# A change to a kernel

A Trainium2 kernel in raw Bass. Each change is traced through the code before it is run; then its result is given, and at the end why.

## The inputs

From the reference program:

~~~python
D_MODEL = 1024
BATCH = 1
SEQ = 1024
DEPTH = 1
N_ATTN_HEADS = 8
ATTN_HEAD_DIM = 64
N_KV_GROUPS = 2
Q_LORA_RANK = 256
N_IDX_HEADS = 8
IDX_HEAD_DIM = 64
TOPK_MAX = 256
Q_BLOCK = 128
N_BUCKETS = 32
MAX_DISTANCE = 128
N_REC_HEADS = 4
REC_HEAD_DIM = 128
CHUNK = 64
FFN_HIDDEN = -(-8 * D_MODEL // (3 * 256)) * 256
ATTN_WIDTH = N_ATTN_HEADS * ATTN_HEAD_DIM
KV_WIDTH = N_KV_GROUPS * ATTN_HEAD_DIM
IDX_Q_WIDTH = N_IDX_HEADS * IDX_HEAD_DIM
REC_WIDTH = N_REC_HEADS * REC_HEAD_DIM
IN_SPLITS = [Q_LORA_RANK, KV_WIDTH, KV_WIDTH, IDX_HEAD_DIM, N_IDX_HEADS,
             REC_WIDTH, REC_WIDTH, REC_WIDTH, REC_WIDTH, 2 * D_MODEL]
IN_WIDTH = sum(IN_SPLITS)
IN_POINTS = [int(p) for p in np.cumsum(IN_SPLITS)[:-1]]
EPS = 1e-6
kernel_name = "hybrid_dsa_hgrn2_gated_block"
_drawn_inputs = setup_inputs
def setup_inputs(seed: int = 0) -> dict:
    key = jax.random.key(seed)
    ks = jax.random.split(key, 20)
    f32 = jnp.float32
    def w(k, shape, fan_in):
        return jax.random.normal(k, shape, f32) * (fan_in ** -0.5)
    def gain(k, shape):
        return 1.0 + 0.02 * jax.random.normal(k, shape, f32)
    return {
        "x": jax.random.normal(ks[0], (BATCH, SEQ, D_MODEL), f32),
        "c": jax.random.normal(ks[1], (BATCH, D_MODEL), f32),
        "w_ada": w(ks[2], (DEPTH, D_MODEL, 6 * D_MODEL), D_MODEL),
        "b_ada": 0.02 * jax.random.normal(ks[3], (DEPTH, 6 * D_MODEL), f32),
        "norm1_w": gain(ks[4], (DEPTH, D_MODEL)),
        "w_in": w(ks[5], (DEPTH, D_MODEL, IN_WIDTH), D_MODEL),
        "q_norm_w": gain(ks[6], (DEPTH, Q_LORA_RANK)),
        "w_uq": w(ks[7], (DEPTH, Q_LORA_RANK, ATTN_WIDTH), Q_LORA_RANK),
        "w_uq_idx": w(ks[8], (DEPTH, Q_LORA_RANK, IDX_Q_WIDTH), Q_LORA_RANK),
        "rel_bias": 0.5 * jax.random.normal(ks[9], (N_BUCKETS, N_ATTN_HEADS), f32),
        "lb_logits": 0.5 * jax.random.normal(ks[10], (DEPTH + 1, REC_WIDTH), f32),
        "rec_norm_w": gain(ks[11], (DEPTH, REC_HEAD_DIM)),
        "w_branch_attn": w(ks[12], (DEPTH, ATTN_WIDTH, D_MODEL), ATTN_WIDTH),
        "w_branch_rec": w(ks[13], (DEPTH, REC_WIDTH, D_MODEL), REC_WIDTH),
        "w_out": w(ks[14], (DEPTH, D_MODEL, D_MODEL), D_MODEL),
        "norm2_w": gain(ks[15], (DEPTH, D_MODEL)),
        "w_ffn_gate": w(ks[16], (DEPTH, D_MODEL, FFN_HIDDEN), D_MODEL),
        "w_ffn_up": w(ks[17], (DEPTH, D_MODEL, FFN_HIDDEN), D_MODEL),
        "w_ffn_down": w(ks[18], (DEPTH, FFN_HIDDEN, D_MODEL), FFN_HIDDEN),
        "final_norm_w": gain(ks[19], (D_MODEL,)),
    }
def setup_inputs(seed=0):
    import zlib
    import numpy as np
    out = dict(_drawn_inputs(seed))
    spreads = {}
    factors = {'norm1_w': 5.87,
     'q_norm_w': 8.0,
     'lb_logits': 5.801,
     'rec_norm_w': 8.0,
     'norm2_w': 15.811,
     'final_norm_w': 7.777,
     'rel_bias': 6.254}
    for name, (base, spread) in spreads.items():
        noise = np.random.default_rng([zlib.crc32(name.encode()), seed]).standard_normal(out[name].shape)
        drawn = base * np.exp(spread * noise) if base else spread * noise
        out[name] = __import__('jax').numpy.asarray(drawn.astype(out[name].dtype))
    for name, factor in factors.items():
        out[name] = (out[name] * factor).astype(out[name].dtype)
    return out
~~~

## The kernel

This version passes the check below. Parts that the changes do not touch are left out, as marked.

~~~python
import math
from contextlib import ExitStack
import numpy as np
import concourse.bass as bass
from concourse import mybir
F32 = mybir.dt.float32
F32R = mybir.dt.float32r
I32 = mybir.dt.int32
U8 = mybir.dt.uint8
BF16 = mybir.dt.bfloat16
ALU = mybir.AluOpType
ACT = mybir.ActivationFunctionType
AX = mybir.AxisListType
P = 128
SEQ = 1024
D = 1024
KD = D // P
NT = SEQ // P
HALF = 512
NH = 8
HD = 64
# ... lines 22 to 28 left out
FF = 2816
KF = FF // P
# ... lines 31 to 38 left out
        self.order, self.src, self.dst, self.slot, self.full, self.free = [], {}, {}, {}, {}, {}
        self.fills, self.last = [0] * slots, [(None, None)] * slots
    def add(self, name, slot, src, dst, done, over=None):
        self.order.append(name)
        self.src[name], self.dst[name], self.slot[name] = src, dst, slot
        self.fills[slot] += len(dst) if isinstance(dst, list) else 1
        self.full[name] = 16 * self.fills[slot]
# ... lines 46 to 58 left out
def build(nc, ctx, T):
    def sb(name, shape, dt=F32):
        return ctx.enter_context(nc.sbuf_tensor(name, shape, dt))
    def sem(name):
        return ctx.enter_context(nc.semaphore(name))
    arena = sb("arena", [P, 47616])
    arena_base = nc.sbuf_base - 4 * 47616
    def rounded(name, off, *dims):
        return nc.alloc_sbuf_tensor_at(name, [P, *dims], F32R, offset=arena_base + 4 * off)
    def own(name, off, *dims):
        return nc.alloc_sbuf_tensor_at(name, [P, *dims], F32, offset=arena_base + 4 * off)[:]
    def at(off, *dims):
        n = 1
        for d in dims:
            n *= d
        ap = arena[:, off:off + n]
        if len(dims) == 2:
            ap = ap.rearrange("p (a b) -> p a b", a=dims[0])
        if len(dims) == 3:
            ap = ap.rearrange("p (a b c) -> p a b c", a=dims[0], b=dims[1])
        return ap
    A0, B0, C0, D0, E0, F0, G0, H0 = 0, 8192, 12288, 16384, 20480, 25088, 29184, 43520
# ... lines 81 to 93 left out
    cqT = at(G0 + 2048, 2, SEQ)
# ... lines 95 to 123 left out
    raw = own("raw", H0, 4, SEQ)
    w_hi = [rounded(f"w_hi{i}", o, SEQ) for i, o in enumerate((22528, 40960))]
    w_lo = [rounded(f"w_lo{i}", o + SEQ, SEQ) for i, o in enumerate((22528, 40960))]
    spill = [at(D0 + 2048 + HALF * i, HALF) for i in range(2)]
    spill_q = [at(G0 + 8192 + HALF * i, HALF) for i in range(2)]
    gate_in = [own(f"gate_in{i}", F0 + 2048 * i, 2, SEQ) for i in range(2)]
    y_tmp = own("y_tmp", G0 + 8192, 2, SEQ)
    mixT = own("mixT", B0, KD * SEQ)
    x1 = own("x1", A0, NT, D)
    mix_hi = [rounded(f"mix_hi{i}", D0 + 1024 * i, HALF) for i in range(2)]
# ... lines 134 to 151 stand in the diff
    c_act = sb("c_act", [P, KD])
    c_wide = sb("c_wide", [P, KD, P])
    mod = sb("mod", [P, 32])
    pick = sb("pick", [P, 1])
    gain1 = sb("gain1", [P, KD])
    gain2 = sb("gain2", [P, KD])
# ... lines 158 to 172 left out
    e_hi = [nc.alloc_sbuf_tensor_at(f"e_hi{i}", [P, SEQ], F32R, offset=o) for i, o in enumerate(early_at)]
    e_lo = [nc.alloc_sbuf_tensor_at(f"e_lo{i}", [P, SEQ], F32R, offset=o + 4 * SEQ) for i, o in enumerate(early_at)]
    brow = sb("brow", [NH, 384])
    rb_sb = sb("rb_sb", [NB, NH])
    bk_sb = at(E0 + 1024, 384)[0:NB, :]
# ... lines 178 to 183 stand in the diff
    far_max = sb("far_max", [P, 2])
    pp = [ctx.enter_context(nc.psum_tensor(f"pp{i}", [P, 1024], F32)) for i in range(4)]
    bank = [pp[i // 2][:, (i % 2) * 512:(i % 2) * 512 + 512] for i in range(8)]
    bias_d = nc.dram_tensor("bias_rows", [NH, 384], F32, kind="Internal").ap()
    x1_d = nc.dram_tensor("x1_rows", [SEQ, D], F32, kind="Internal").ap().rearrange("(t p) d -> t p d", p=P)
    q_d = nc.dram_tensor("queries_t", [4 * P, SEQ], F32, kind="Internal").ap()
# ... lines 190 to 195 stand in the diff
        return w[:, c0:c0 + n].rearrange("(k p) c -> p k c", p=P)
    w_in = T["w_in"][0]
# ... lines 198 to 216 left out
    pj_full = sem("pj_full")
# ... lines 218 to 262 left out
    qi_full = sem("qi_full")
# ... lines 264 to 297 left out
    raw_full = [sem(f"raw_full{i}") for i in range(4)]
    hi_ready = sem("hi_ready")
    lo_ready = sem("lo_ready")
    w_used = sem("w_used")
    st_hi = sem("st_hi")
    st_lo = sem("st_lo")
# ... lines 304 to 307 left out
    res_full = sem("res_full")
    res_gated = sem("res_gated")
    x1_ready = sem("x1_ready")
    x1_stored = [sem(f"x1_stored{i}") for i in range(2)]
    sq4_done = sem("sq4_done")
    xn2_ready = sem("xn2_ready")
    t2_full = sem("t2_full")
# ... lines 315 to 322 stand in the diff
    dn_gated = sem("dn_gated")
# ... lines 324 to 342 left out
    ADA_COLS = [0, D, HALF, D + HALF]
# ... lines 344 to 359 left out
    def plan_rows(name, cols):
        for q in range(4):
            rows = w_in[2 * q * P:2 * (q + 1) * P, :].rearrange("(k p) c -> p k c", p=P)
# ... lines 363 to 400 left out
        return ring_buf[:, s].rearrange("p k c -> p (k c)"), e_hi[e % 2][:, :], e_lo[e % 2][:, :]
# ... lines 402 to 408 stand in the diff
        return 32 * (n // 4 + 1) if n < KD else 16 * (KD // 4) + 16 * (n // 4 + 1)
    def split_hi(act, n, i=0, per=0):
        act.wait_ge(raw_full[n % 4], i * (4 * per) + raw_count(n))
        if n >= 2:
            act.wait_ge(w_used, i * per + (n - 1))
        act.activation(w_hi[n % 2][:, :], raw[:, n % 4, :], ACT.Copy).then_inc(hi_ready, 1)
    def split_lo(dve, n, i=0, per=0):
        dve.wait_ge(hi_ready, i * per + (n + 1))
        dve.tensor_tensor(w_lo[n % 2][:, :], raw[:, n % 4, :], w_hi[n % 2][:, :].bitcast(F32), ALU.subtract).then_inc(lo_ready, 1)
    def split_product(out, pairs, start=True, stop=True):
        for k, (ah, al, bh, bl) in enumerate(pairs):
            nc.tensor.matmul(out, ah, bh, start=start and k == 0, stop=False)
# ... lines 421 to 426 stand in the diff
    REC_TILES += [("gate", q, j) for q in (2, 3) for j in range(4)]
# ... lines 428 to 434 left out
    ORDER = list(reversed(range(NT)))
# ... lines 436 to 442 left out
    def _(sp):
        rows = [
# ... lines 445 to 459 left out
        def load(name):
            for signal, value in ring.free[name]:
                sp.wait_ge(signal, value)
            dst, src = ring.dst[name], ring.src[name]
# ... lines 464 to 468 left out
        def ada_columns(j):
            for q in range(4):
                src = w_ada[2 * q * P:2 * (q + 1) * P, ADA_COLS[j]:ADA_COLS[j] + HALF].rearrange("(k p) c -> p k c", p=P)
# ... lines 472 to 494 left out
        for i, part in enumerate((2, 5)):
# ... lines 496 to 540 left out
        def out_tile(i):
            n = S_WO + i
            raw_free(n)
            sp.dma_start(raw[:, n % 4, :], wo[:, i % KD, :]).then_inc(raw_full[n % 4], 16)
# ... lines 545 to 549 left out
        sp.wait_ge(w_used, KD)
        for t in range(NT):
            sp.dma_start(x1[:, t, :], x_d[t]).then_inc(x_loaded[t], 16)
        for i in range(4, 2 * KD):
            out_tile(i)
# ... lines 555 to 579 stand in the diff
        sp.dma_start(fin_row, T["final_norm_w"].rearrange("(o d) -> o d", o=1).broadcast_to([P, D])).then_inc(fin_loaded, 16)
        with sp.Fori(2, DN_LOOP) as i:
            down_steps(0, range(2, 6), i)
        down_steps(1, range(2))
        with sp.Fori(0, DN_LOOP) as i:
            down_steps(1, range(2, 6), i)
# ... lines 586 to 590 left out
    def _(pool):
# ... lines 592 to 680 left out
        for i, (b, h) in enumerate(ITEMS):
# ... lines 682 to 684 left out
            pool.tensor_tensor(near[i % 2][:, 0:n], bias8[:, h, 256 - n:256], W[b][:, P * (b + 1) - n:P * (b + 1)],
                               ALU.add).then_inc(near_ready, 1)
        for t in range(NT):
# ... lines 688 to 693 stand in the diff
            pool.tensor_tensor(x1b[:, t, :], x1b[:, t, :], res2_tmp[t % 2], ALU.add).then_inc(x2_ready, 1)
# ... lines 695 to 700 left out
    def _(act):
# ... lines 702 to 710 left out
        def split_to(last):
            while hi_done[0] <= last:
                e = hi_done[0]
                name = E_NAMES[e]
                raw_tile, hi, _ = split_views(name)
# ... lines 716 to 760 left out
        for hf in range(2):
# ... lines 762 to 766 left out
        for hf in range(2):
# ... lines 768 to 793 left out
        for hf in range(2):
# ... lines 795 to 894 left out
        for hf in range(2):
# ... lines 896 to 976 left out
        def stationary_hi(st, src):
            hi = mix_hi if st < ST_DN else hid_hi
            act.activation(hi[st % 2][:, :], src, ACT.Copy).then_inc(st_hi, 1)
        def square(t):
            act.wait_ge(x1_ready, t + 1)
            if t:
                act.wait_ge(sq4_done, t)
            act.activation(sq_tmp, x1[:, t, :], ACT.Square, accum_out=ss[:, t:t + 1]).then_inc(sq4_done, 1)
            act.dma_start(x1_d[t], x1[:, t, :]).then_inc(x1_stored[t // 4], 16)
        def root(hf):
            act.wait_ge(mean_ready, hf + 5)
            act.activation(rstd[:, 4 * hf:4 * hf + 4], ss[:, 8 + 4 * hf:12 + 4 * hf], ACT.Sqrt).then_inc(root_ready, 1)
        for i in range(2 * KD):
            th, k = divmod(i, KD)
            if i == 13:
                for t in range(4):
                    square(t)
            if i == 14:
                root(0)
# ... lines 996 to 1034 stand in the diff
                if t:
                    act.wait_ge(sq5_done, t)
# ... lines 1037 to 1042 stand in the diff
        down_steps(1, range(2))
        with act.Fori(0, 3) as i:
            down_steps(1, range(2, 6), i)
        final_sums(0)
        with act.Fori(3, DN_LOOP) as i:
            down_steps(1, range(2, 6), i)
        final_sums(1)
    @block.tensor
# ... lines 1051 to 1057 stand in the diff
        def turn4(dst, tiles):
            for c, a in enumerate(tiles):
                last = pe.transpose(dst[:, c * P:(c + 1) * P], a, ident[:, :])
            return last
# ... lines 1062 to 1094 left out
        def key_part(name, b0, ks):
            e = E[name]
            pe.wait_ge(e_lo_ready, e + 1)
            for k in ks:
                pe.wait_ge(hT_lo_first, k + 1)
                pe.wait_ge(hT_lo_second, k + 1)
                for hf in range(2):
                    cols = slice(hf * HALF, (hf + 1) * HALF)
# ... lines 1103 to 1116 left out
        def token_major(n, name, width):
            for q in range(4):
# ... lines 1119 to 1121 left out
                for t in range(NT):
                    cols = slice(t * P, (t + 1) * P)
# ... lines 1124 to 1132 left out
        def one_tile(name, g0):
            e = E[name]
            pe.wait_ge(e_lo_ready, e + 1)
            for hf in range(2):
# ... lines 1137 to 1143 left out
                cols = slice(hf * HALF, (hf + 1) * HALF)
                split_product(bank[g % 2], [(e_hi[e % 2][:, k * P:(k + 1) * P], e_lo[e % 2][:, k * P:(k + 1) * P],
                                             hT_hi[:, k, cols], hT_lo[:, k, cols]) for k in range(KD)]).then_inc(pj_full, 1)
        one_tile(("rf", 0), G_RF0)
        pe.wait_ge(cqn_ready, 1)
        for n in range(4):
            kk, hf = divmod(n, 2)
            turn4(bank[2 + n], [cq_tok[:, 4 * hf + t, kk * P:(kk + 1) * P] for t in range(4)]).then_inc(cqt_full, 1)
        use("uqi")
        w_qi = ring_uq[ring.slot["uqi"]]
        pe.wait_ge(cqt_free, 4)
        for m in range(4):
# ... lines 1156 to 1162 stand in the diff
        def query_half(x):
# ... lines 1164 to 1170 stand in the diff
                pe.wait_ge(pj_free, G_RF0 + 2)
            if p >= 2:
# ... lines 1173 to 1186 left out
        def half(x):
            name, hf = REC_TILES[x // 2], x % 2
            e, g = E[name], G_GATE[0] + x
            cols = slice(hf * HALF, (hf + 1) * HALF)
# ... lines 1191 to 1216 left out
        def rec_first(h):
# ... lines 1218 to 1224 left out
            for k in range(2):
                turn4(bank[2 + k], [zT[nz % 2][:, c * P:(c + 1) * P] for c in range(4 * k, 4 * k + 4)]).then_inc(kl_full, 1)
# ... lines 1227 to 1232 left out
        def rec_last(h):
            pe.wait_ge(lv_free, LV * h + LV)
            pe.wait_ge(state_ready, h + 1)
            for k in range(2):
                for c in range(4 * k, 4 * k + 4):
# ... lines 1238 to 1244 stand in the diff
        for i in range(16):
            last = pe.matmul(bank[2][:, i:i + 1], ada_acc[i // 8][:, i % 8 * P:(i % 8 + 1) * P], vrows[:, 0:1], start=True, stop=True)
# ... lines 1247 to 1312 left out
        def turn(i):
            b, h = ITEMS[i]
            pe.wait_ge(p_ready, i + 1)
            for k in range((b + 4) // 4):
# ... lines 1317 to 1324 left out
                turn4(out, [p_buf[i % 2][:, c * P:(c + 1) * P] for c in range(4 * k, min(4 * k + 4, b + 1))]).then_inc(pt_full, 1)
        def weigh(i):
# ... lines 1327 to 1329 left out
                pe.wait_ge(pt_free2, i + 1)
# ... lines 1331 to 1337 stand in the diff
            turn4(bank[b % 2], [attn_tok[:, m * P:(m + 1) * P] for m in range(4)]).then_inc(at_full, 1)
# ... lines 1339 to 1356 left out
        for m in range(KD):
            pe.wait_ge(lo_ready, m + 1)
            if m >= 2:
                pe.wait_ge(y_gated, m - 1)
            for r, (hi, lo) in enumerate(((attn_hi, attn_lo), (rec_hi, rec_lo))):
                for hf in range(2):
                    cols = slice(hf * HALF, (hf + 1) * HALF)
                    w = [slice((4 * r + k) * P, (4 * r + k + 1) * P) for k in range(4)]
# ... lines 1365 to 1378 stand in the diff
                    last.then_inc(full, 1)
        pe.wait_ge(y_gated, KD)
        for i in range(2 * KD):
# ... lines 1382 to 1428 stand in the diff
                down_steps(th, range(2, 6), i)
            down_steps(th, range(KF - 4, KF))
    @block.vector
    def _(dve):
# ... lines 1433 to 1763 left out
        def stationary_lo(st, src, i=0):
            hi, lo = (mix_hi, mix_lo) if st < ST_DN else (hid_hi, hid_lo)
            dve.wait_ge(st_hi, i * 4 + (st + 1))
            dve.tensor_tensor(lo[st % 2][:, :], src, hi[st % 2][:, :].bitcast(F32), ALU.subtract).then_inc(st_lo, 1)
# ... lines 1768 to 1777 left out
        def norm2(hf):
            dve.wait_ge(sq4_done, 4 * hf + 4)
            dve.tensor_scalar(ss[:, 8 + 4 * hf:12 + 4 * hf], ss[:, 4 * hf:4 * hf + 4], 1.0 / D, EPS, ALU.mult, ALU.add).then_inc(mean_ready, 1)
            dve.wait_ge(root_ready, hf + 5)
            link(dve.reciprocal(rstd[:, 8 + 4 * hf:12 + 4 * hf], rstd[:, 4 * hf:4 * hf + 4]))
            if hf == 0:
                dve.wait_ge(x1_stored[0], 16 * 4)
            for t in range(4 * hf, 4 * hf + 4):
                dve.tensor_scalar(xn2[t], x1[:, t, :], rstd[:, 8 + t:9 + t], None, ALU.mult).then_inc(xn2_ready, 1)
        for i in range(2 * KD):
            th, k = divmod(i, KD)
# ... lines 1789 to 1794 left out
            if i == KD + 1:
                gate_res(2)
# ... lines 1797 to 1846 stand in the diff
        def final_norm(hf):
            dve.wait_ge(sq5_done, 4 * hf + 4)
            dve.tensor_scalar(ss[:, 24 + 4 * hf:28 + 4 * hf], ss[:, 16 + 4 * hf:20 + 4 * hf], 1.0 / D, EPS, ALU.mult, ALU.add).then_inc(mean_ready, 1)
            dve.wait_ge(root_ready, hf + 7)
            link(dve.reciprocal(rstd[:, 24 + 4 * hf:28 + 4 * hf], rstd[:, 16 + 4 * hf:20 + 4 * hf]))
            for t in range(4 * hf, 4 * hf + 4):
                dve.scalar_tensor_tensor(x1b[:, t, :], x1b[:, t, :], rstd[:, 24 + t:25 + t], fin_row, ALU.mult, ALU.mult).then_inc(y_ready, 1)
# ... lines 1854 to 1903 left out
~~~

## The check

Each version is built for the chip and then run in the instruction-level simulator with its race detector on. The run must end, and the outputs must be finite and agree with the reference within bounds. A version can fail by a data race, a semaphore race, a deadlock, NaN or inf, wrong values, a read of memory that it has not written, or a refusal by the build. The simulator fills memory that was never written with NaN and refuses most reads of bytes that still belong to an earlier tile.

## Change 1, to the kernel above

~~~diff
--- before.py
+++ after.py
@@ -134,18 +134,27 @@
     mix_lo = [rounded(f"mix_lo{i}", D0 + 1024 * i + HALF, HALF) for i in range(2)]
     res_tmp = [own(f"res_tmp{i}", D0 + 2048 + 1024 * i, D) for i in range(2)]
     sq_tmp = own("sq_tmp", D0 + 4096, D)
-    h2_hi, h2_lo = rounded("h2_hi", 24576, KD, SEQ), rounded("h2_lo", 32768, KD, SEQ)
-    xn2 = [x1[:, t, :] for t in range(4)] + [own(f"xn2_{t}", B0 + D * t, D) for t in range(4)]
-    h2_tmp = [own(f"h2_tmp{i}", D0 + HALF * i, HALF) for i in range(2)]
-    hidT = own("hidT", A0, KF * SEQ)
+    COMBO = {2: 24576, 4: 28672, 1: 0, 3: 4096, 5: 8192, 7: 12288, 6: 16384}
+    cb_hi = {q: rounded(f"cb_hi{q}", o, 4, HALF) for q, o in COMBO.items()}
+    cb_lo = {q: rounded(f"cb_lo{q}", o + 2048, 4, HALF) for q, o in COMBO.items()}
+    cb_sum = {q: own(f"cb_sum{q}", o + 2048, 4, HALF) for q, o in COMBO.items()}
+    h2_part = [[own(f"h2_part{f}{t}", 32768 + 2048 * (f + 2 * t), 4, HALF) for t in range(2)] for f in range(2)]
+    xn2 = [x1[:, t, :] for t in range(4)] + [own(f"xn2_{t}", B0 + D * t, D) for t in range(4, NT)]
+    wp_at = [22528, 23552, 40960, 41984]
+    wp_hi = [rounded(f"wp_hi{i}", o, HALF) for i, o in enumerate(wp_at)]
+    wp_lo = [rounded(f"wp_lo{i}", o + HALF, HALF) for i, o in enumerate(wp_at)]
+    wp_sum = [own(f"wp_sum{i}", o + HALF, HALF) for i, o in enumerate(wp_at)]
+    stage = [own(f"stage{j}", 36864 + SEQ * j, SEQ) for j in range(2)]
+    hid_in = [own(f"hid_in{i}", 34816 + HALF * i, HALF) for i in range(4)]
     x1b = own("x1b", 24576, NT, D)
     hid_hi = [rounded(f"hid_hi{i}", 32768 + 1024 * i, HALF) for i in range(2)]
     hid_lo = [rounded(f"hid_lo{i}", 32768 + 1024 * i + HALF, HALF) for i in range(2)]
-    res2_tmp = [own(f"res2_tmp{i}", 34816 + 1024 * i, D) for i in range(2)]
+    res2_tmp = [own(f"res2_tmp{i}", 1024 * i, D) for i in range(2)]
     fin_row = own("fin_row", 36864, D)
     sq2_tmp = own("sq2_tmp", 37888, D)
     ring_buf = at(H0, 4, 8, P)
     ring_uq = [at(H0 + 1024 * i, 2, 512) for i in range(4)]
+    part_at = {(0, 2): at(22016, HALF), (0, 5): at(43008, HALF), (1, 5): at(20480, HALF), (1, 1): at(20992, HALF)}
     ident = sb("ident", [P, P])
     vrows = sb("vrows", [P, P])
     vcol = sb("vcol", [P, V_END])
@@ -178,6 +187,7 @@
     silu_buf = [bias8.rearrange("p h j -> p (h j)")[:, HALF * i:HALF * (i + 1)] for i in range(4)]
     g1_row = c_wide.rearrange("p k c -> p (k c)")
     g2_row = scan_gate[:, :]
+    part_at[(0, 1)], part_at[(1, 2)] = g1_row[:, 0:HALF], g1_row[:, HALF:D]
     nmax = sb("nmax", [P, 16])
     rsum = sb("rsum", [P, 16])
     rinv = sb("rinv", [P, 8])
@@ -190,6 +200,7 @@
     rg_d = nc.dram_tensor("rec_gate", [SEQ, RW], F32, kind="Internal").ap()
     g2_d = nc.dram_tensor("gate2_row", [1, D], F32, kind="Internal").ap()
     gates_d = nc.dram_tensor("gates_t", [2 * D, SEQ], F32, kind="Internal").ap()
+    hid_d = nc.dram_tensor("hidden_t", [FF, SEQ], F32, kind="Internal").ap()
     x_d = T["x"][0].rearrange("(t p) d -> t p d", p=P)
     out_d = T["out"][0].rearrange("(t p) d -> t p d", p=P)
     def wtile(w, c0, n=P):
@@ -315,8 +326,13 @@
     t2_read = sem("t2_read")
     h2_hi_ready = sem("h2_hi_ready")
     h2_ready = sem("h2_ready")
-    g_full = sem("g_full")
-    up_full = sem("up_full")
+    sum_ready = sem("sum_ready")
+    part_copied = sem("part_copied")
+    mixed = sem("mixed")
+    combined = sem("combined")
+    hid_stored = sem("hid_stored")
+    h2_sum_pool = sem("h2_sum_pool")
+    h2_sum_dve = sem("h2_sum_dve")
     silu_ready = sem("silu_ready")
     hid_ready = sem("hid_ready")
     dn_full = sem("dn_full")
@@ -402,7 +418,6 @@
     SCORED = list(range(TOPK // P, NT))
     S_WO = KD
     S_FF = S_WO + 2 * KD
-    S_DN = S_FF + 2 * KF
     ST_DN = 2 * KD
     DN_LOOP = (KF - 2) // 4
     def raw_count(n):
@@ -421,6 +436,50 @@
             nc.tensor.matmul(out, ah, bl, start=False, stop=False)
             last = nc.tensor.matmul(out, al, bh, start=False, stop=stop and k == len(pairs) - 1)
         return last
+    FF_PAIRS = KF // 2
+    FIRST = [(m, q) for q in (2, 4, 5, 1, 3, 7, 6) for m in range(2)]
+    LATER = [(m, q) for m in range(2) for q in (2, 5, 1, 4, 3, 7, 6)]
+    PER = len(FIRST)
+    S_DN = S_FF + PER * FF_PAIRS
+    PEELED, TURNS = 3, (FF_PAIRS - 3) // 2
+    WEIGHTS_OF = {1: ((0, 0), (1, 1), ALU.add), 2: ((1, 0), (1, 1), ALU.add), 3: ((0, 0),), 4: ((1, 1),), 5: ((0, 0), (0, 1), ALU.add),
+                  6: ((1, 0), (0, 0), ALU.subtract), 7: ((0, 1), (1, 1), ALU.subtract)}
+    INPUTS_OF = {1: ((0, 0), (1, 1), ALU.add), 2: ((0, 0),), 3: ((0, 1), (1, 1), ALU.subtract), 4: ((1, 0), (0, 0), ALU.subtract), 5: ((1, 1),),
+                 6: ((0, 0), (0, 1), ALU.add), 7: ((1, 0), (1, 1), ALU.add)}
+    BANK_OF = {2: 0, 5: 1, 1: 2, 4: 3, 3: 0, 7: 1, 6: 2}
+    COMBO_ORDER = [2, 4, 5, 1, 3, 7, 6]
+    COPIED = (2, 5, 1)
+    COPY_BEFORE = {3: 2, 7: 5, 6: 1}
+    STEPS_OF = {4: (0,), 3: (1,), 7: (2, 3), 6: (4, 5)}
+    def product(n):
+        p, x = divmod(n, PER)
+        m, q = (LATER if p else FIRST)[x]
+        return p, x, m, q
+    def rank(n, kinds):
+        p, x, _, _ = product(n)
+        order = LATER if p else FIRST
+        return p * 2 * len(kinds) + sum(q in kinds for _, q in order[:x + 1])
+    def copy_rank(p, m, q):
+        order = [a for a in (LATER if p else FIRST) if a[1] in COPIED]
+        return 6 * p + order.index((m, q)) + 1
+    def mix_rank(p, m, step):
+        return 4 * p + 2 * m + step
+    def steps_at(p, m, q):
+        if p == 0 and m:
+            return {7: (0, 1, 2, 3), 6: (4, 5)}.get(q, ())
+        return STEPS_OF.get(q, ())
+    def combine_rank(p, m, step):
+        order = [(a, b) for a, q in (LATER if p else FIRST) for b in steps_at(p, a, q)]
+        return 12 * p + order.index((m, step)) + 1
+    def out_part(m, s):
+        return stage[s // 2][:, s % 2 * HALF:(s % 2 + 1) * HALF] if m else silu_buf[s]
+    def ff_raw(p, i=0):
+        return i * 32 + (16 * (KD // 4) + 16 * (S_FF // 4 + p + 1))
+    def ff_weight(m, part):
+        r, c = part
+        return raw[:, 2 * m + r, c * HALF:(c + 1) * HALF]
+    def dn_raw(u, i=0):
+        return i * 32 + (ff_raw(FF_PAIRS - 1) + 32 * (u // 4 + 1))
     UNITS = 9
     LV = 9
     REC_TILES = [("gate", 0, j) for j in range(4)] + [("rf", 2), ("rq", 2)] + [("gate", 1, j) for j in range(4)] + [("rf", 3), ("rq", 3)]
@@ -555,25 +614,43 @@
         wg = T["w_ffn_gate"][0].rearrange("(k p) c -> p k c", p=P)
         wu = T["w_ffn_up"][0].rearrange("(k p) c -> p k c", p=P)
         wd = T["w_ffn_down"][0].rearrange("(f p) c -> p f c", p=P)
-        def ffn_tiles(i):
+        def ffn_tile(p, m, i=0):
             for j in range(2):
-                for m, w in enumerate((wg, wu)):
-                    n = S_FF + 2 * j + m
-                    sp.wait_ge(lo_ready, i * 4 + (n - 3))
-                    sp.dma_start(raw[:, n % 4, :].rearrange("p (k c) -> p k c", c=P), w[:, :, bass.ds(i * 256 + j * P, P)]).then_inc(raw_full[n % 4], 16)
-        ffn_tiles(0)
-        with sp.Fori(1, KF // 2) as i:
-            ffn_tiles(i)
+                sp.dma_start(raw[:, 2 * m + j, :].rearrange("p (k c) -> p k c", c=P),
+                             (wg, wu)[m][:, :, bass.ds(i * 512 + (p * 256 + j * P), P)]).then_inc(raw_full[2 * m + j], 16)
+        def store_hidden(p, i=0):
+            sp.wait_ge(hid_ready, i * 8 + (4 * p + 4))
+            for j in range(2):
+                sp.dma_start(hid_d[bass.ds(i * 512 + (p * 256 + j * P), P), :], stage[j]).then_inc(hid_stored, 16)
+        def pair_tiles(p, i=0):
+            for m in range(2):
+                sp.wait_ge(lo_ready, i * (2 * PER) + (S_FF + (PER * (p - 1) + 7 * (m + 1) if p > 1 else 13 + m)))
+                ffn_tile(p, m, i)
+            store_hidden(p - 1, i)
+        for m in range(2):
+            for j in range(2):
+                sp.wait_ge(lo_ready, S_FF + 2 * m + j - 3)
+            ffn_tile(0, m)
+        for p in range(1, PEELED):
+            pair_tiles(p)
+        with sp.Fori(0, TURNS) as i:
+            for p in range(PEELED, PEELED + 2):
+                pair_tiles(p, i)
         def down_steps(th, steps, i=0):
             for f in steps:
-                n = S_DN + th * KF + f
-                sp.wait_ge(lo_ready, i * 4 + (n - 3))
-                sp.dma_start(raw[:, n % 4, :].unsqueeze(1), wd[:, bass.ds(i * 4 + f, 1), :]).then_inc(raw_full[n % 4], 16)
-        down_steps(0, range(2))
-        with sp.Fori(0, 2) as i:
-            down_steps(0, range(2, 6), i)
+                u = th * KF + f
+                if u < 4 and isinstance(i, int):
+                    sp.wait_ge(lo_ready, S_DN - (7 if u < 2 else 0))
+                else:
+                    sp.wait_ge(st_lo, i * 4 + (ST_DN + u - 3))
+                sp.dma_start(raw[:, u % 4, :].unsqueeze(1), wd[:, bass.ds(i * 4 + f, 1), :]).then_inc(raw_full[u % 4], 16)
+                sp.dma_start(hid_in[u % 4], hid_d[bass.ds(i * 512 + f * P, P), th * HALF:(th + 1) * HALF]).then_inc(raw_full[u % 4], 16)
+        down_steps(0, range(4))
+        store_hidden(FF_PAIRS - 1)
+        down_steps(0, range(4, 10))
         for hf in range(2):
             sp.wait_ge(x1_stored[hf], 16 * 4)
+        sp.wait_ge(hid_stored, 32 * FF_PAIRS)
         sp.wait_ge(w_used, S_DN)
         for t in range(NT):
             sp.dma_start(x1b[:, t, :], x1_d[t]).then_inc(x_loaded[t], 16)
@@ -688,6 +765,53 @@
             pool.wait_ge(res_gated, t + 1)
             pool.wait_ge(x_loaded[t], 32)
             pool.tensor_tensor(x1[:, t, :], x1[:, t, :], res_tmp[t % 2], ALU.add).then_inc(x1_ready, 1)
+        def weight_sum(n, i=0):
+            p, x, m, q = product(n)
+            if len(WEIGHTS_OF[q]) < 3:
+                return
+            a, b, op = WEIGHTS_OF[q]
+            for r in range(2):
+                pool.wait_ge(raw_full[2 * m + r], ff_raw(p, i))
+            pool.wait_ge(w_used, i * (2 * PER) + (S_FF + n - 3 if n >= 4 else S_FF - 1))
+            pool.tensor_tensor(wp_sum[n % 4], ff_weight(m, a), ff_weight(m, b), op).then_inc(sum_ready, 1)
+        def mix_parts(p, m, i=0):
+            two, five, one = (part_at[(m, q)] for q in COPIED)
+            pool.wait_ge(part_copied, i * 12 + max(copy_rank(p, m, q) for q in COPIED))
+            if p:
+                pool.wait_ge(hid_stored if m else hid_ready, i * (64 if m else 8) + (32 if m else 4) * p)
+            pool.tensor_tensor(out_part(m, 0), one, five, ALU.subtract).then_inc(mixed, 1)
+            pool.tensor_tensor(out_part(m, 3), one, two, ALU.subtract).then_inc(mixed, 1)
+        def product_done(n, i=0):
+            p, x, m, q = product(n)
+            if x in ((3, 10) if p else (7, 10)):
+                if n == 10:
+                    pool.wait_ge(h2_sum_dve, 8)
+                mix_parts(p, int(x == 10), i)
+        def combo_sum(q, k):
+            a, b, op = INPUTS_OF[q]
+            pool.wait_ge(t2_read, 5 + k if q == 4 else 13 + k if q in (3, 6) else 9 + k)
+            if q == 3:
+                pool.wait_ge(x1_stored[1], 16 * 4)
+                pool.wait_ge(xn2_ready, NT)
+            if q in (6, 7):
+                pool.wait_ge(t2_read, 16)
+            pool.tensor_tensor(cb_sum[q][:, k, :], h2_part[a[0]][a[1]][:, k, :], h2_part[b[0]][b[1]][:, k, :], op).then_inc(h2_sum_pool, 1)
+        weight_sum(0)
+        weight_sum(1)
+        for k in range(4):
+            combo_sum(4, k)
+        for n in range(4, PEELED * PER):
+            product_done(n - 4)
+            weight_sum(n)
+            if n in (5, 7, 9, 11):
+                for k in range(2):
+                    combo_sum({5: 1, 7: 3, 9: 7, 11: 6}[n], k)
+        with pool.Fori(0, TURNS) as i:
+            for n in range(PEELED * PER, (PEELED + 2) * PER):
+                product_done(n - 4, i)
+                weight_sum(n, i)
+        for n in range(PER * FF_PAIRS - 4, PER * FF_PAIRS):
+            product_done(n)
         for t in range(NT):
             pool.wait_ge(dn_gated, t + 1)
             pool.wait_ge(x_loaded[t], 48)
@@ -996,39 +1120,74 @@
             split_hi(act, S_WO + i)
             act.wait_ge(mix_ready, k + 1)
             stationary_hi(i, mixT[:, k * SEQ + th * HALF:k * SEQ + (th + 1) * HALF])
-        split_hi(act, S_FF)
-        split_hi(act, S_FF + 1)
-        for g in range(2 * KD):
-            hf, k = divmod(g, KD)
-            if g == KD:
-                for t in range(4, NT):
-                    square(t)
-                root(1)
-            act.wait_ge(t2_read, g + 1)
-            act.activation(h2_hi[:, k, hf * HALF:(hf + 1) * HALF], h2_tmp[g % 2], ACT.Copy).then_inc(h2_hi_ready, 1)
-        def two_hidden(i):
-            for j in range(2):
-                for hf in range(2):
-                    if hf:
-                        act.wait_ge(w_used, i * 4 + (S_FF + 2 * j + 1))
-                    else:
-                        act.wait_ge(g_full, i * 2 + (j + 1))
-                    if not isinstance(i, int):
-                        act.wait_ge(hid_ready, i * 4 + (2 * j + hf - 3))
-                    act.activation(silu_buf[2 * j + hf], bank[4 * j + hf], ACT.Silu).then_inc(silu_ready, 1)
-                for m in range(2):
-                    split_hi(act, S_FF + 2 * j + m + 2, i, 4)
-        two_hidden(0)
-        with act.Fori(1, KF // 2) as i:
-            two_hidden(i)
+        def weight_hi(n, i=0):
+            p, x, m, q = product(n)
+            of = WEIGHTS_OF[q]
+            if len(of) == 3:
+                act.wait_ge(sum_ready, i * 20 + rank(n, (1, 2, 5, 6, 7)))
+                src = wp_sum[n % 4]
+            else:
+                act.wait_ge(raw_full[2 * m + of[0][0]], ff_raw(p, i))
+                act.wait_ge(w_used, i * (2 * PER) + (S_FF + n - 3 if n >= 4 else S_FF))
+                src = ff_weight(m, of[0])
+            act.activation(wp_hi[n % 4][:, :], src, ACT.Copy).then_inc(hi_ready, 1)
+        def silu(p, m_tile, t, i):
+            s = 2 * m_tile + t
+            act.wait_ge(combined, i * 24 + combine_rank(p, 0, {2: 0, 1: 1, 0: 3, 3: 5}[s]))
+            act.activation(silu_buf[s], silu_buf[s], ACT.Silu).then_inc(silu_ready, 1)
+        def product_done(n, i=0):
+            p, x, m, q = product(n)
+            act.wait_ge(w_used, i * (2 * PER) + (S_FF + n + 1))
+            if q in COPIED:
+                act.activation(part_at[(m, q)], bank[4 * m + BANK_OF[q]], ACT.Copy).then_inc(part_copied, 1)
+            if x == (6 if p else 12):
+                silu(p, 1, 0, i)
+                silu(p, 0, 1, i)
+                if p == 0:
+                    silu(p, 0, 0, i)
+            if x == 7 and p:
+                silu(p, 0, 0, i)
+            if x == (8 if p else 13):
+                silu(p, 1, 1, i)
+        def combo_hi(q, k):
+            a = INPUTS_OF[q]
+            if len(a) == 3:
+                src = cb_sum[q][:, k, :]
+                if q == 4 or k < 2:
+                    act.wait_ge(h2_sum_pool, k + 1 if q == 4 else 4 + 2 * [1, 3, 7, 6].index(q) + k + 1)
+                else:
+                    act.wait_ge(h2_sum_dve, 2 * [1, 3, 7, 6].index(q) + k - 1)
+            else:
+                src = h2_part[a[0][0]][a[0][1]][:, k, :]
+                act.wait_ge(t2_read, k + 1 if q == 2 else 9 + k)
+            act.activation(cb_hi[q][:, k, :], src, ACT.Copy).then_inc(h2_hi_ready, 1)
+        for n in range(4):
+            weight_hi(n)
+        for q in (2, 4):
+            for k in range(4):
+                combo_hi(q, k)
+        for t in range(4, NT):
+            square(t)
+        root(1)
+        for n in range(4, PEELED * PER):
+            product_done(n - 4)
+            weight_hi(n)
+            if n in (5, 7, 9, 11, 13):
+                for k in range(4):
+                    combo_hi({5: 5, 7: 1, 9: 3, 11: 7, 13: 6}[n], k)
+        with act.Fori(0, TURNS) as i:
+            for n in range(PEELED * PER, (PEELED + 2) * PER):
+                product_done(n - 4, i)
+                weight_hi(n, i)
+        def down_hi(u, i=0):
+            act.wait_ge(raw_full[u % 4], dn_raw(u, i))
+            act.wait_ge(w_used, i * 4 + (S_DN - 2 if u == 0 else S_DN + u - 1))
+            act.activation(w_hi[(u + 1) % 2][:, :], raw[:, u % 4, :], ACT.Copy).then_inc(hi_ready, 1)
         def down_steps(th, steps, i=0):
             for f in steps:
-                st = ST_DN + th * KF + f
-                if th or f >= 2:
-                    split_hi(act, S_DN + th * KF + f, i, 4)
-                else:
-                    act.wait_ge(hid_ready, 2 * KF)
-                stationary_hi(st, hidT[:, bass.ds(i * (4 * SEQ) + (f * SEQ + th * HALF), HALF)])
+                u = th * KF + f
+                down_hi(u, i)
+                stationary_hi(ST_DN + u, hid_in[u % 4])
         def final_sums(hf):
             for t in range(4 * hf, 4 * hf + 4):
                 act.wait_ge(x2_ready, t + 1)
@@ -1037,6 +1196,8 @@
                 act.activation(sq2_tmp, x1b[:, t, :], ACT.Square, accum_out=ss[:, 16 + t:17 + t]).then_inc(sq5_done, 1)
             act.wait_ge(mean_ready, hf + 7)
             act.activation(rstd[:, 16 + 4 * hf:20 + 4 * hf], ss[:, 24 + 4 * hf:28 + 4 * hf], ACT.Sqrt).then_inc(root_ready, 1)
+        for n in range(PER * FF_PAIRS - 4, PER * FF_PAIRS):
+            product_done(n)
         down_steps(0, range(2))
         with act.Fori(0, DN_LOOP) as i:
             down_steps(0, range(2, 6), i)
@@ -1051,7 +1212,7 @@
     def _(pe):
         def use(name):
             pe.wait_ge(ring_full[ring.slot[name]], ring.full[name])
-        def product(out, pairs):
+        def whole(out, pairs):
             for k, (a, b) in enumerate(pairs):
                 last = pe.matmul(out, a, b, start=(k == 0), stop=(k == len(pairs) - 1))
             return last
@@ -1156,7 +1317,7 @@
             for hf in range(2):
                 if m:
                     pe.wait_ge(qi_free, 2 * m + hf - 1)
-                product(bank[6 + hf], [(w_qi[:, k, m * P:(m + 1) * P], cqT[:, k, hf * HALF:(hf + 1) * HALF]) for k in range(2)]).then_inc(qi_full, 1)
+                whole(bank[6 + hf], [(w_qi[:, k, m * P:(m + 1) * P], cqT[:, k, hf * HALF:(hf + 1) * HALF]) for k in range(2)]).then_inc(qi_full, 1)
         pe.wait_ge(qi_free, 8)
         use("uq")
         w_q = ring_uq[ring.slot["uq"]]
@@ -1164,7 +1325,7 @@
             m, hf = divmod(x, 2)
             g = G_UQ + x
             pe.wait_ge(pj_free, g - 1)
-            product(bank[g % 2], [(w_q[:, k, m * P:(m + 1) * P], cqT[:, k, hf * HALF:(hf + 1) * HALF]) for k in range(2)]).then_inc(pj_full, 1)
+            whole(bank[g % 2], [(w_q[:, k, m * P:(m + 1) * P], cqT[:, k, hf * HALF:(hf + 1) * HALF]) for k in range(2)]).then_inc(pj_full, 1)
         for p, (b, hp) in enumerate([(b, hp) for b in SCORED for hp in range(NIH // 2)]):
             n = P * (b + 1)
             if p == 0:
@@ -1238,7 +1399,7 @@
                     pairs = [(pT_rec[:, c, :], ri_tok[:, c, h * P:(h + 1) * P])]
                     if c:
                         pairs.append((qaT[:, c * P:(c + 1) * P], states[:, c, :]))
-                    last = product(bank[2 + k][:, (c % 4) * P:(c % 4 + 1) * P], pairs)
+                    last = whole(bank[2 + k][:, (c % 4) * P:(c % 4 + 1) * P], pairs)
                 last.then_inc(ro_full, 1)
         pe.wait_ge(sc_relu, len(SCORED) * NIH)
         pe.wait_ge(ada_summed, len(LATE_STEPS) + 2)
@@ -1331,7 +1492,7 @@
             turn_of = i // NH
             if h == 0 and turn_of >= 2:
                 pe.wait_ge(attn_lo_ready, turn_of - 1)
-            product(bank[turn_of % 2][:, h * HD:(h + 1) * HD],
+            whole(bank[turn_of % 2][:, h * HD:(h + 1) * HD],
                     [(pT[i % 4][:, c, :], v_tok[:, c, (h // 4) * HD:(h // 4 + 1) * HD]) for c in range(b + 1)]).then_inc(pv_full, 1)
         def attn_out(b):
             pe.wait_ge(o_read, b + 1)
@@ -1365,14 +1526,14 @@
                     last = split_product(bank[4 * (m % 2) + 2 * r + hf],
                                          [(w_hi[m % 2][:, w[k]], w_lo[m % 2][:, w[k]], hi[:, k, cols], lo[:, k, cols]) for k in range(4)])
                 last.then_inc(w_used if r else y_full, 1)
-        def rows(n, ah, al, full, start=False, stop=False, gated=None):
+        def rows(w, ah, al, full, start=False, stop=False, gated=None):
             for t in range(4):
                 a = slice(t * P, (t + 1) * P)
                 if gated:
                     pe.wait_ge(gated[0], gated[1] + t)
                 for dh in range(2):
                     cols = slice(dh * HALF, (dh + 1) * HALF)
-                    last = split_product(bank[2 * t + dh], [(ah[:, a], al[:, a], w_hi[n % 2][:, cols], w_lo[n % 2][:, cols])], start, stop)
+                    last = split_product(bank[2 * t + dh], [(ah[:, a], al[:, a], w_hi[w][:, cols], w_lo[w][:, cols])], start, stop)
                 if t == 3:
                     last.then_inc(w_used, 1)
                 elif stop:
@@ -1382,47 +1543,42 @@
             th, k = divmod(i, KD)
             pe.wait_ge(lo_ready, S_WO + i + 1)
             pe.wait_ge(st_lo, i + 1)
-            rows(S_WO + i, mix_hi[i % 2], mix_lo[i % 2], res_full, k == 0, k == KD - 1, (res_gated, 1) if i == KD else None)
+            rows((S_WO + i) % 2, mix_hi[i % 2], mix_lo[i % 2], res_full, k == 0, k == KD - 1, (res_gated, 1) if i == KD else None)
         def turn_xn2(hf):
             pe.wait_ge(xn2_ready, 4 * hf + 4)
-            for k in range(KD):
-                g = hf * KD + k
+            for x in range(KD):
+                g, k = hf * KD + x, (x + 4 * hf) % KD
                 if g >= 4:
                     pe.wait_ge(t2_read, g - 3)
-                turn4(bank[4 + g % 4], [xn2[4 * hf + t][:, k * P:(k + 1) * P] for t in range(4)]).then_inc(t2_full, 1)
-        def hidden(j, m, hf, i=0):
-            n = S_FF + 2 * j + m
-            if hf == 0:
-                pe.wait_ge(lo_ready, i * 4 + (n + 1))
-            if not isinstance(i, int):
-                pe.wait_ge(hid_ready, i * 4 + (2 * j + hf - 3))
-            last = split_product(bank[4 * j + 2 * m + hf],
-                                 [(w_hi[n % 2][:, k * P:(k + 1) * P], w_lo[n % 2][:, k * P:(k + 1) * P],
-                                   h2_hi[:, k, hf * HALF:(hf + 1) * HALF], h2_lo[:, k, hf * HALF:(hf + 1) * HALF]) for k in range(KD)])
-            last.then_inc(w_used if hf else (up_full if m else g_full), 1)
+                turn4(bank[(1, 2, 5, 6)[g % 4]], [xn2[4 * hf + t][:, k * P:(k + 1) * P] for t in range(4)]).then_inc(t2_full, 1)
+        def strassen(n, i=0):
+            p, x, m, q = product(n)
+            pe.wait_ge(lo_ready, i * (2 * PER) + (S_FF + n + 1))
+            if p == 0:
+                pe.wait_ge(h2_ready, 4 * (COMBO_ORDER.index(q) + 1))
+            if q in COPY_BEFORE:
+                pe.wait_ge(part_copied, i * 12 + copy_rank(p, m, COPY_BEFORE[q]))
+            elif p:
+                pe.wait_ge(combined, i * 24 + combine_rank(p - 1, m, 5))
+            split_product(bank[4 * m + BANK_OF[q]], [(wp_hi[n % 4][:, k * P:(k + 1) * P], wp_lo[n % 4][:, k * P:(k + 1) * P],
+                                                      cb_hi[q][:, k, :], cb_lo[q][:, k, :]) for k in range(4)]).then_inc(w_used, 1)
         pe.wait_ge(res_gated, NT)
         turn_xn2(0)
-        pe.wait_ge(h2_ready, KD)
-        for m in range(2):
-            hidden(0, m, 0)
+        for n in range(4):
+            strassen(n)
         turn_xn2(1)
-        pe.wait_ge(h2_ready, 2 * KD)
-        for m in range(2):
-            hidden(0, m, 1)
-        for m in range(2):
-            for hf in range(2):
-                hidden(1, m, hf)
-        with pe.Fori(1, KF // 2) as i:
-            for j in range(2):
-                for m in range(2):
-                    for hf in range(2):
-                        hidden(j, m, hf, i)
+        pe.wait_ge(t2_read, 2 * KD)
+        for n in range(4, PEELED * PER):
+            strassen(n)
+        with pe.Fori(0, TURNS) as i:
+            for n in range(PEELED * PER, (PEELED + 2) * PER):
+                strassen(n, i)
         def down_steps(th, steps, i=0):
             for f in steps:
                 n, st = S_DN + th * KF + f, ST_DN + th * KF + f
                 pe.wait_ge(lo_ready, i * 4 + (n + 1))
                 pe.wait_ge(st_lo, i * 4 + (st + 1))
-                rows(n, hid_hi[st % 2], hid_lo[st % 2], dn_full, f == 0, f == KF - 1, (dn_gated, 1) if th and f == 0 else None)
+                rows((n + 1) % 2, hid_hi[st % 2], hid_lo[st % 2], dn_full, f == 0, f == KF - 1, (dn_gated, 1) if th and f == 0 else None)
         for th in range(2):
             down_steps(th, range(2))
             with pe.Fori(0, DN_LOOP - 1) as i:
@@ -1797,50 +1953,98 @@
                 gate_res(3)
             if i == 13:
                 norm2(0)
-        split_lo(dve, S_FF)
         for t in range(4, NT):
             gate_res(t)
-        split_lo(dve, S_FF + 1)
         def h2_read(g):
-            k = g % KD
+            hf, x = divmod(g, KD)
+            k = (x + 4 * hf) % KD
             dve.wait_ge(t2_full, g + 1)
-            if g >= 2:
-                dve.wait_ge(h2_ready, g - 1)
-            dve.tensor_scalar(h2_tmp[g % 2], bank[4 + g % 4], gain2[:, k:k + 1], mod[:, 16 + k:17 + k], ALU.mult, ALU.add).then_inc(t2_read, 1)
-        def h2_rest(g):
-            hf, k = divmod(g, KD)
-            cols = slice(hf * HALF, (hf + 1) * HALF)
-            dve.wait_ge(h2_hi_ready, g + 1)
-            dve.tensor_tensor(h2_lo[:, k, cols], h2_tmp[g % 2], h2_hi[:, k, cols].bitcast(F32), ALU.subtract).then_inc(h2_ready, 1)
-        for hf in range(2):
-            if hf:
-                norm2(1)
-            for k in range(KD):
-                h2_read(hf * KD + k)
-                if k:
-                    h2_rest(hf * KD + k - 1)
-            h2_rest(hf * KD + KD - 1)
-        dve.wait_ge(x1_stored[1], 16 * 4)
-        def two_hidden(i):
-            for j in range(2):
-                split_lo(dve, S_FF + 2 * j + 2, i, 4)
-                for hf in range(2):
-                    dve.wait_ge(silu_ready, i * 4 + (2 * j + hf + 1))
-                    if hf:
-                        dve.wait_ge(w_used, i * 4 + (S_FF + 2 * j + 2))
-                    else:
-                        dve.wait_ge(up_full, i * 2 + (j + 1))
-                    dve.tensor_tensor(hidT[:, bass.ds(i * (2 * SEQ) + (j * SEQ + hf * HALF), HALF)], bank[4 * j + 2 + hf], silu_buf[2 * j + hf],
-                                      ALU.mult).then_inc(hid_ready, 1)
-                split_lo(dve, S_FF + 2 * j + 3, i, 4)
-        two_hidden(0)
-        with dve.Fori(1, KF // 2) as i:
-            two_hidden(i)
+            dve.tensor_scalar(h2_part[k // 4][hf][:, k % 4, :], bank[(1, 2, 5, 6)[g % 4]], gain2[:, k:k + 1], mod[:, 16 + k:17 + k], ALU.mult,
+                              ALU.add).then_inc(t2_read, 1)
+        def weight_lo(n, i=0):
+            p, x, m, q = product(n)
+            of = WEIGHTS_OF[q]
+            src = wp_sum[n % 4] if len(of) == 3 else ff_weight(m, of[0])
+            dve.wait_ge(hi_ready, i * (2 * PER) + (S_FF + n + 1))
+            dve.tensor_tensor(wp_lo[n % 4][:, :], src, wp_hi[n % 4][:, :].bitcast(F32), ALU.subtract).then_inc(lo_ready, 1)
+        def combo_sum(q, k):
+            a, b, op = INPUTS_OF[q]
+            dve.wait_ge(t2_read, 16)
+            if q == 3:
+                dve.wait_ge(x1_stored[1], 16 * 4)
+                dve.wait_ge(xn2_ready, NT)
+            dve.tensor_tensor(cb_sum[q][:, k, :], h2_part[a[0]][a[1]][:, k, :], h2_part[b[0]][b[1]][:, k, :], op).then_inc(h2_sum_dve, 1)
+        def combo_lo(q, k):
+            a = INPUTS_OF[q]
+            src = cb_sum[q][:, k, :] if len(a) == 3 else h2_part[a[0][0]][a[0][1]][:, k, :]
+            dve.wait_ge(h2_hi_ready, 4 * COMBO_ORDER.index(q) + k + 1)
+            dve.tensor_tensor(cb_lo[q][:, k, :], src, cb_hi[q][:, k, :].bitcast(F32), ALU.subtract).then_inc(h2_ready, 1)
+        def combine(p, m, step, i):
+            s = (2, 1, 0, 0, 3, 3)[step]
+            out = out_part(m, s)
+            if step == 0 and p:
+                dve.wait_ge(hid_stored if m else hid_ready, i * (64 if m else 8) + (32 if m else 4) * p)
+            if step < 2:
+                dve.wait_ge(part_copied, i * 12 + copy_rank(p, m, 5 if step else 2))
+                other = part_at[(m, 5 if step else 2)]
+            else:
+                if step in (2, 4):
+                    dve.wait_ge(mixed, i * 8 + mix_rank(p, m, step // 2))
+                else:
+                    dve.wait_ge(combined, i * 24 + (combine_rank(p, m, step) - 1))
+                other = out
+            dve.tensor_tensor(out, bank[4 * m + (3, 0, 1, 3, 2, 0)[step]], other, ALU.add).then_inc(combined, 1)
+        def gate_hidden(p, i):
+            for x, s in enumerate((2, 1, 0, 3)):
+                dve.wait_ge(silu_ready, i * 8 + (4 * p + x + 1))
+                dve.wait_ge(combined, i * 24 + combine_rank(p, 1, (0, 1, 3, 5)[x]))
+                dve.tensor_tensor(out_part(1, s), out_part(1, s), silu_buf[s], ALU.mult).then_inc(hid_ready, 1)
+        def product_done(n, i=0):
+            p, x, m, q = product(n)
+            if not steps_at(p, m, q):
+                return
+            dve.wait_ge(w_used, i * (2 * PER) + (S_FF + n + 1))
+            if p == 0 and m and q == 7:
+                dve.wait_ge(h2_sum_pool, 12)
+                dve.wait_ge(h2_sum_dve, 8)
+            for step in steps_at(p, m, q):
+                combine(p, m, step, i)
+            if q == 6 and m:
+                gate_hidden(p, i)
+        for n in range(4):
+            weight_lo(n)
+        for x in range(KD):
+            h2_read(x)
+            if x:
+                combo_lo(2 if x <= 4 else 4, (x - 1) % 4)
+        combo_lo(4, 3)
+        norm2(1)
+        for n in range(4, PEELED * PER):
+            product_done(n - 4)
+            weight_lo(n)
+            if n == 5:
+                for x in range(KD):
+                    h2_read(KD + x)
+                    if x >= 4:
+                        combo_lo(5, x - 4)
+            if n in (7, 9, 11, 13):
+                q = {7: 1, 9: 3, 11: 7, 13: 6}[n]
+                for k in range(2, 4):
+                    combo_sum(q, k)
+                for k in range(4):
+                    combo_lo(q, k)
+        with dve.Fori(0, TURNS) as i:
+            for n in range(PEELED * PER, (PEELED + 2) * PER):
+                product_done(n - 4, i)
+                weight_lo(n, i)
+        for n in range(PER * FF_PAIRS - 4, PER * FF_PAIRS):
+            product_done(n)
         def down_steps(th, steps, i=0):
             for f in steps:
-                if th or f >= 2:
-                    split_lo(dve, S_DN + th * KF + f, i, 4)
-                stationary_lo(ST_DN + th * KF + f, hidT[:, bass.ds(i * (4 * SEQ) + (f * SEQ + th * HALF), HALF)], i)
+                u = th * KF + f
+                dve.wait_ge(hi_ready, i * 4 + (S_DN + u + 1))
+                dve.tensor_tensor(w_lo[(u + 1) % 2][:, :], raw[:, u % 4, :], w_hi[(u + 1) % 2][:, :].bitcast(F32), ALU.subtract).then_inc(lo_ready, 1)
+                stationary_lo(ST_DN + u, hid_in[u % 4], i)
         dve.wait_ge(gb_loaded, 48)
         def gate_down(t):
             gate_rows(t, dn_full, S_DN + KF * (t // 4 + 1), res2_tmp, g2_row, dn_gated, x2_ready)
~~~

### Trace

1. Hunks in order.
- Arena: `h2_hi/h2_lo`, `h2_tmp` and `hidT` go. `cb_*`, `h2_part`, `wp_*`, `stage`, `hid_in` and `part_at` arrive. `xn2[4..7]` and `res2_tmp` move.
- Two `part_at` entries alias `g1_row`. DRAM `hid_d` is new.
- `g_full` and `up_full` go, seven semaphores arrive.
- Strassen tables: PER=14, S_FF=24, S_DN=24+154=178, PEELED=3, TURNS=4.
- SP: `ffn_tile`, `store_hidden`, and down steps that load `hid_in` from `hid_d`.
- Pool: weight sums, mixes, combo sums.
- ACT: `weight_hi`, bank copies, silu, `down_hi`.
- PE: rename to `whole`, turns into banks 1, 2, 5, 6, `strassen`.
- DVE: low parts, combines, gating.

2. Is the algebra right? C[r][t] = sum over c of W(r,c)·X(c,t), and the tables are the seven Strassen products. Slot s=2r+t':
- s=2: bank3 (M4) + M2 = C21, which is tile 1, half 0.
- s=1: bank0 (M3) + M5 = C12.
- s=0: M1−M5 + bank1 (M7) + bank3 (M4) = C11.
- s=3: M1−M2 + bank2 (M6) + bank0 (M3) = C22.

`out_part` puts s in `stage[s // 2]`, half `s % 2`, which matches the rows of `hid_d`. The values are correct.

3. Counts. `raw_count(n)` for n≥8 is 32+16(n//4+1), and `ff_raw(p)` is 32+16(6+p+1). So pair 0 gives 144, following 128 for n=20..23. One loop trip covers two pairs and adds 32. `ff_raw(10)`=304, and each down step puts two DMAs on `raw_full`, so `dn_raw(0)`=336. `rank` gives 10 sums per pair, and `i * 20` fits. `mix_rank(p, m, step // 2)` gives 4p+2m+1 for step 2 (first mix, s=0) and +2 for step 4 (s=3). These agree with Pool.

4. Does a raw refill overtake its readers? For p>1, SP waits `lo_ready ≥ S_FF+14(p−1)+7(m+1)`, the end of that m's seven products. For p=1 it waits 13+m, the last products of each m in FIRST. Every `weight_lo` follows its ACT and Pool reads through `hi_ready` and `sum_ready`. Closed.

5. The `wp` ring of four. Slot n%4 is rewritten after `w_used ≥ S_FF+n−3`, the completion of product n−4.
- For n<4, Pool waits S_FF−1=23, which is out-projection i=14. `wp0` and `wp1` sit at 22528..24575, which is `w_hi[0]/w_lo[0]`, last used at i=14 ((8+14)%2=0).
- `wp2` and `wp3` alias `w[1]`. They belong to q=4, have no sum, and ACT waits 24.

Each wait covers the buffer it overwrites.

6. Is there a deadlock in the prologue?
- ACT `weight_hi(0..3)` feeds DVE `weight_lo(0..3)` after `gate_res(4..7)`. Then come `h2_read(0..7)` and the combos of q=2 and q=4.
- PE `strassen(0..3)` needs `h2_ready` 4 and 8, then `turn_xn2(1)` needs `norm2(1)`. That needs the ACT squares, which follow `combo_hi(4)`.
- At n=5, DVE `h2_read(8..15)` with `combo_lo(5)` needs ACT `combo_hi(5)` at ACT's n=5. That needs `w_used` 26 and Pool sum n=5, both available.
- Pool q=1, k=0,1 needs `t2_read` 9 and 10.
- DVE at n=7 first runs `product_done(3)`, where `steps_at(0,1,4)` is empty. At n=6, `combine(0,0,0)` needs copy 1, issued at ACT n=4.
- ACT n=13 `combo_hi(6)` needs `h2_sum_dve` 8 from DVE n=13. Before that, DVE `product_done(8)` (m=0, q=3, step 1) needs copy (0,5), which is done.
- Pool `product_done(10)` at n=14 waits for `h2_sum_dve` 8, which does not depend on it. Pool `product_done(7)` at n=11 needs the copy of (0,1), rank 5, from ACT n=10.

No cycle appears.

7. PSUM in pair 0. Products 0..3 write banks 0, 4, 3, 7, while the turns use 1, 2, 5, 6. `pe.wait_ge(t2_read, 2 * KD)` precedes products into banks 1, 5, 2, 6. Products q=3, 7, 6 wait for the copy of the bank they overwrite.

Can ACT and DVE read one bank together? ACT reads banks 0, 1 and 2 for its copies. DVE's combines read them only after `w_used` of the overwriting product, which waited for that copy. Bank 3 is read by DVE alone.

8. PSUM in later pairs. q=2, 5, 1, 4 wait `combine_rank(p−1, m, 5)`. In pair 0 the order is (0,0),(0,1),(0,2),(0,3),(1,0..3),(0,4),(0,5),(1,4),(1,5), so the ranks are 10 and 12. Step 3 waits rank−1, which is its step 2, and step 5 waits on step 4. The banks are free when rewritten.

9. Are the `part_at` buffers rewritten under a reader? The copy for p follows product (p,m,2), which waited on step 5 of p−1, itself behind `mixed` 4(p−1)+2m+2. Closed.
- `part_at[(0,1)]` and `(1,2)` alias `g1_row`, read by `gate_res`. PE waits `res_gated` NT before these products.
- (1,5) at 20480 and (1,1) at 20992 overlap `sq_tmp` (20480..21503). ACT copies them after `w_used` 30, which follows `xn2_ready` 8 and therefore the squares.

10. Overlays of the `cb` buffers.
- q=1 covers 0..4095, which is `xn2[0..3]`. Its turns finished before `t2_read` 9, and `x1_stored[0]` was waited on before `xn2_ready`.
- q=3 covers `x1[4..7]` and waits `x1_stored[1]` and `xn2_ready`.
- q=5 covers 8192..12287, the old `mixT`. `xn2[4..7]` is now 12288..16383, so q=5 misses it.
- q=7 covers `xn2[4..7]` and waits `t2_read` 16.
- q=6 covers `mix_hi/lo` and `res_tmp` (16384..20479). Pool's adds precede `xn2_ready` 8.
- `h2_part[0][1]` is at 36864 and `[1][1]` at 38912. `stage` (36864..38911) overlays `[0][1]`, whose readers are the q=3 and q=6 sums. Pool's first stage write waits `h2_sum_dve` 8, and its own sums are covered through copy (1,1), which ACT issues at n=11, after `combo_hi(3)`. Its q=6 sums at n=11 are earlier Pool instructions on the same partitions. DVE waits on both sum semaphores.

11. Does the down phase read `hid_d` before it is stored? `down_steps(0, range(4))` loads rows f=0..3 without a `hid_stored` wait. For u=0,1 the wait is `lo_ready ≥ 171`, which is n=146 (pair 10, x=6). DVE issues that after `product_done(142)`. Its last `hid_stored` wait was at pair 9, m=1, step 0, for 32·9=288, which covers pairs 0..8. Later f are gated by `st_lo`, after DVE's pair-10 wait for 320. Rows f=20,21 are loaded after `sp.wait_ge(hid_stored, 32 * FF_PAIRS)`. `hid_in` (34816..36863) overlays `h2_part[1][0]`, which is long finished.

12. Can `hid_stored` be met by other increments? Store p waits `hid_ready` 4p+4, which follows DVE's wait for 32p. At most one pair is in flight, and every wait is on a whole multiple of 32. The two DMAs on `raw_full` are likewise waited on as a total.

13. Does the first down matmul overwrite a bank still being read? It writes banks 0..7 after `lo_ready` 179 and `st_lo` 17. DVE issues those after the last combines. They come later on the same engine, and gating waits `combined` 132 before them. `down_hi(0)` writes `w_hi[1]` (`wp2`, product 150) after `w_used` 176, which is product 151. `w_lo[1]` is `wp3`, product 151. `down_hi(1)` waits 178. The `x1b` load waits `w_used` S_DN. `hid_hi` carries no printed wait of its own beyond `down_hi`'s `S_DN+u−1`, which frees slot u−2. Raw slot reuse waits `st_lo`, issued after the `w_lo` read on DVE.

14. Silu in place. It waits for the combine of its slot, and the next write waits `hid_ready` 4p. The order 2, 1, 0, 3 matches `gate_hidden`. Some lines using `brow`, `bias8` and `gate_rows` are left out.

15. No step found a certain fault. The riskiest access is Pool's first `stage[0]` write over `h2_part[0][1]`, closed by `pool.wait_ge(h2_sum_dve, 8)` and, for its own q=6 reads, only by queue order. The early `hid_d` load comes next, closed by DVE's `hid_stored` wait. The forecast is a pass, with a data race as the residual risk.

Verdict before the run: it passes the check (chance of passing: 66 in 100).

### Result

The version passed the check. It also gave the right result on a Trainium2 chip.

## Why change 1 passed

A near version failed with a data race:

~~~text
RaceCondition: Single-core race (core 0)
WRITE(raw_56) without proper synchronization with prior op READ(raw_56) which is DVE instruction #1381, but this WRITE is only synchronized with DVE instructions through #1380. The current op is SDMA packets on HWDGE queue of SP (qSPDynamicHW) engines 0,1,2,3,4,5,6,7,8,9,10,11,12,13,14,15 (#270 on engine 0).
Prior Instruction I-12741 : DVE TensorTensor wait:S[hi_ready]>=R[DVE_tmp_12738] out=[dt.float32r@w_lo1_60_set:[[1024, 128], [1, 1024]]] in=[dt.float32@raw_56_set+2048:[[4096, 128], [1, 1024]], dt.float32@w_hi1_58_set:[[1024, 128], [1, 1024]]] op=AluOpType.subtract  update:S[lo_ready]++1
[cut]
~~~

From that version to this one:

~~~diff
--- before.py
+++ after.py
@@ -640,5 +640,5 @@
             for f in steps:
                 u = th * KF + f
-                if u < 4:
+                if u < 4 and isinstance(i, int):
                     sp.wait_ge(lo_ready, S_DN - (7 if u < 2 else 0))
                 else:
~~~

The weakest place is the refill of the four `raw` and `hid_in` slots in SP's `down_steps`. The rule comes from the code: a slot may be loaded again only after DVE has read the tile loaded four steps earlier, and `sp.wait_ge(st_lo, i * 4 + (ST_DN + u - 3))` enforces it. The other branch waits on a constant `lo_ready` value, S_DN − 7 = 171 for u < 2 and S_DN = 178 for u = 2, 3, which suits only the first four tiles.

Inside `sp.Fori(2, DN_LOOP)`, `down_steps(0, range(2, 6), i)` has u = 2, 3 again, while the real tile is 4i + u. `isinstance(i, int)` sends those trips to the `st_lo` wait. For i = 2, u = 2 (tile 10) that wait is 8 + 16 + 2 − 3 = 23, the increment that follows DVE's read of tile 6.

With `if u < 4:` alone, the wait on 178 was already met. SP's last `st_lo` wait was 22 (tile 9), covering DVE through tile 5. The message fits: the read is `raw_56_set+2048` (slot 2), the output is `w_lo1`, and the `hi_ready` wait is in a register, so the instruction stands in DVE's loop. It is #1381, one past #1380, likely tile 6 against the load of tile 10. On a chip that load could overwrite weights still being read (not run).

The trace in hindsight. Step 13 held the deciding rule, "Raw slot reuse waits `st_lo`", but never ran SP's loop, so the `isinstance(i, int)` guard went untested and step 15 ranked other accesses as riskiest.

Step 11, "Later f are gated by `st_lo`": the peeled u = 2, 3 wait `lo_ready` 178; `st_lo` starts at u = 4.

Step 15, "only by queue order": `h2_sum_dve` 8 follows `weight_lo(13)`, hence `hi_ready` 38 and `sum_ready` 10, raised by `weight_sum(13)`, which Pool issues after its q=6 sums.

Step 14 named left-out lines without resting on them. The detector reported no race at the `stage` write or the early `hid_d` load.

To carry over. When one helper serves both peeled steps and a `Fori` body, evaluate every Python condition on the step index for the loop call too, since the index there lacks the `i * 4` term. Check that a wait meant for the first tiles is not taken on later trips in place of the slot-reuse wait.
